# A change to a kernel

A Trainium2 kernel in raw Bass. Each change is traced through the code before it is run; then its result is given, and at the end why.

## The inputs

From the reference program:

~~~python
D_MODEL = 2048
BATCH = 1
SEQ = 256
DEPTH = 1
CHUNK = 64
EPS = 1e-6
S5_GROUPS = 32
S5_GROUP_DIM = 16
S5_WIDTH = S5_GROUPS * S5_GROUP_DIM
S5_STATE = 64
S5_DT_MIN = 1e-3
S5_DT_MAX = 1e-1
HG_HEADS = 6
HG_DK = 128
HG_DV = 128
HG_KEY_WIDTH = HG_HEADS * HG_DK
HG_WIDTH = HG_HEADS * HG_DV
ML_HEADS = 4
ML_DH = 192
ML_WIDTH = ML_HEADS * ML_DH
ML_CONV = 4
MIX_WIDTH = S5_WIDTH + HG_WIDTH + ML_WIDTH
N_BRANCH = 3
FFN_DIM = 5632
FFN_CONV = 3
IN_WIDTHS = (S5_WIDTH,
             HG_KEY_WIDTH, HG_KEY_WIDTH,
             HG_WIDTH, HG_WIDTH,
             ML_WIDTH, ML_WIDTH, ML_WIDTH,
             ML_HEADS, ML_HEADS,
             N_BRANCH * D_MODEL)
IN_TOTAL = 12040
_first_inputs = first_inputs
_narrow_inputs = first_inputs
MLA_HEADS = 8
Q_LORA = 512
KV_LORA = 512
QK_NOPE = 128
QK_ROPE = 64
V_DIM = 128
ROPE_THETA = 10000.0
Q_BLOCK = 128
DIL_HEADS = 8
DIL_DIM = 128
DIL_PATTERNS = ((128, 1), (512, 4), (2048, 16))
DIL_BLOCK = 64
N_BRANCH_2 = 2
def setup_inputs(seed=0):
    out = dict(first_inputs(seed))
    for name, value in second_inputs(seed + 1).items():
        if name != "x":
            out[name + "_2"] = value
    return out
def setup_inputs(seed=0):
    import zlib
    import numpy as np
    out = dict(_drawn_inputs(seed))
    spreads = {}
    factors = {'g_mix_2': 8.0,
     'b_gate_2': 8.0,
     'g_cq_2': 8.0,
     'w_uq_2': 8.0,
     'g_ckv_2': 8.0,
     'w_ukv_2': 6.286,
     'g_q_nope_2': 8.0,
     'g_q_rope_2': 8.0,
     'g_k_nope_2': 8.0,
     'g_k_rope_2': 8.0,
     'g_q_dil_2': 64.0,
     'g_k_dil_2': 64.0,
     'w_o_mla_2': 6.285,
     'g_ffn_2': 29.765}
    for name, (base, spread) in spreads.items():
        noise = np.random.default_rng([zlib.crc32(name.encode()), seed]).standard_normal(out[name].shape)
        drawn = base * np.exp(spread * noise) if base else spread * noise
        out[name] = __import__('jax').numpy.asarray(drawn.astype(out[name].dtype))
    for name, factor in factors.items():
        out[name] = (out[name] * factor).astype(out[name].dtype)
    return out
~~~

## The kernel

This version passes the check below. Parts that the changes do not touch are left out, as marked.

~~~python
from contextlib import ExitStack
import numpy as np
import concourse.bass as bass
from concourse import mybir
F32 = mybir.dt.float32
R32 = mybir.dt.float32r
I32 = mybir.dt.int32
ALU = mybir.AluOpType
ACT = mybir.ActivationFunctionType
AX = mybir.AxisListType
P = 128
T = 256
TB = T // P
D = 2048
KT = D // P
EPS = 1e-6
RING = 4
UNIT = KT * P
# ... lines 19 to 28 left out
FF = 5632
FF_TILES = FF // P
DOWN = FF_TILES // 4
H_GROUPS = [(0, 2), (2, 4), (4, 8), (8, 12), (12, 16)]
H_POOL = 3
SPLIT_UP = 34
# ... lines 35 to 47 left out
VAT, _n = {}, 0
for _name, _w in VEC:
    VAT[_name] = _n
    _n += _w
VCOLS = _n
# ... lines 53 to 61 left out
class Count:
    def __init__(self, sem):
        self.sem, self.base, self.i, self.per, self.k = sem, 0, None, 0, 0
    def add(self, n=1):
        self.k += n
    def value(self):
        if self.i is None or self.per == 0:
            return self.base + self.k
        return self.i * self.per + (self.base + self.k)
    def enter(self, i, per):
        self.base, self.k, self.i, self.per = self.base + self.k, 0, i, per
    def leave(self, rounds):
        assert self.k == self.per, (self.k, self.per)
        self.base, self.k, self.i, self.per = self.base + self.per * rounds, 0, None, 0
class Units:
    def __init__(self, landed, rounded, lowered, consumed, drained):
        self.pos = 0
        self.landed, self.rounded, self.lowered, self.consumed, self.drained = (
            [Count(s) for s in sems] for sems in (landed, rounded, lowered, consumed, drained))
    def next(self, drained=True, split=False):
        s = self.pos % RING
        self.pos += 1
        self.landed[s].add(16)
        before, free = self.consumed[s].value(), self.drained[s].value()
        self.consumed[s].add()
        if split:
            self.rounded[s].add()
            self.lowered[s].add()
        if drained:
            self.drained[s].add()
        return s, self.landed[s].value(), before, self.consumed[s].value(), free
    def enter(self, i, turns=1, drained=1, split=0):
        self.turns = turns
        for counts, per in ((self.landed, 16), (self.rounded, split), (self.lowered, split),
                            (self.consumed, 1), (self.drained, drained)):
            for c in counts:
                c.enter(i, per * turns)
    def leave(self, n):
        self.pos += (n - 1) * self.turns * RING
        for c in self.landed + self.rounded + self.lowered + self.consumed + self.drained:
            c.leave(n)
    def skip(self, n, drained=True, split=False):
        for _ in range(n):
            self.next(drained, split)
# ... lines 106 to 115 left out
def build(nc, t, out):
    with ExitStack() as ctx:
        def sb(name, shape, dt=F32):
            return ctx.enter_context(nc.sbuf_tensor(name, shape, dt))
        def alias(name, base, shape, at=0):
            return nc.alloc_sbuf_tensor_at(name, shape, R32, offset=base + at * T * 4)
        ring = sb("ring", [P, RING, UNIT])
        ring_base = nc.sbuf_base - RING * UNIT * 4
        xT = sb("xT", [P, KT, T])
        hT = sb("hT", [P, KT, T])
        hT_base = nc.sbuf_base - KT * T * 4
        vec = sb("vec", [P, VCOLS])
# ... lines 128 to 130 left out
        ones = sb("ones", [P, P])
# ... lines 132 to 136 left out
        xms = sb("xms", [P, T])
        xrs = sb("xrs", [P, T])
        xtmp = sb("xtmp", [P, T])
        ARENA = nc.sbuf_bytes_remaining // 4 // 16 * 16
        arena = sb("arena", [P, ARENA])
        arena_base = nc.sbuf_base - ARENA * 4
        def tiles(at, n):
            assert at + n * T <= ARENA, (at + n * T, ARENA)
            return arena[:, at:at + n * T].rearrange("p (k t) -> p k t", t=T)
        w_low = alias("w_low", ring_base, [P, RING, UNIT])
        w_high = alias("w_high", arena_base, [P, RING, UNIT], 94)
# ... lines 148 to 155 stand in the diff
        MT = tiles(0, M_TILES)
        VN = arena[:, 34 * T:46 * T].rearrange("p (b h c) -> p b h c", b=TB, c=P)
        G = tiles(46 * T, 48)
# ... lines 159 to 176 left out
        ACTS = tiles(0, FF_TILES)
        cv = tiles(126 * T, 4)
        P2 = tiles(0, 26)
        VD = arena[:, 26 * T:34 * T].rearrange("p (b h c) -> p b h c", b=TB, c=P)
        G2 = tiles(34 * T, 32)
# ... lines 182 to 192 left out
        bank = [ctx.enter_context(nc.psum_tensor(f"bank{i}", [P, 2, T], F32)) for i in range(8)]
        bank_row = [b[:].rearrange("p a t -> p (a t)") for b in bank]
        def sem(name):
            return ctx.enter_context(nc.semaphore(name))
# ... lines 197 to 199 left out
        consumed = [sem(f"unit_consumed{s}") for s in range(RING)]
        drained = [sem(f"bank_drained{s}") for s in range(RING)]
# ... lines 202 to 205 left out
        dve_chain, act_chain = sem("dve_chain"), sem("act_chain")
        norm_squared, norm_summed = sem("norm_squared"), sem("norm_summed")
        norm_mean, norm_rooted, norm_done = sem("norm_mean"), sem("norm_rooted"), sem("norm_done")
# ... lines 209 to 222 left out
        lb_arg, lb_exp = sem("hg_bound_arg"), sem("hg_bound_exp")
        s5_arg, s5_fn = sem("s5_arg"), sem("s5_function")
        s5_fed, s5_in, s5_states = sem("s5_fed"), sem("s5_input_kept"), sem("s5_states")
# ... lines 226 to 235 stand in the diff
        at_turned, at_pt, at_out, at_kept = sem("at_turned"), sem("at_pt"), sem("at_out"), sem("at_kept")
        at_bias, at_sum = sem("at_bias"), sem("at_biased")
        block = ctx.enter_context(nc.Block())
        def v(name, n=0, rows_=P):
            c = VAT[name] + n
            return vec[0:rows_, c:c + 1]
# ... lines 242 to 246 left out
            return pick[:, part, HEADS - 1 - h:2 * HEADS - 1 - h]
        def each_tile(sq, n):
            return [[(picked(k), sq[:, k])] for k in range(n)]
# ... lines 250 to 255 stand in the diff
                [(picked(h, 1 + a // 64 if b - a < P else 0), MSQ[:, k]) for k, a, b, _ in PIECES[h]]
                for h in range(ML)]),
            dict(src=HO, sq=HSQ, rows=HG, groups=each_tile(HSQ, HG), n=P),
            dict(src=xT, sq=hT, ms=xms, rs=xrs, groups=x_tiles(), n=D),
# ... lines 260 to 274 left out
        def _(sp):
            units = Units(landed, rounded, lowered, consumed, drained)
            for g in range(4):
                sp.dma_start(xT[:, 4 * g:4 * g + 4], t["xT"][:, 4 * g:4 * g + 4]).then_inc(x_landed[g], 16)
            sp.dma_start(vec[:], t["vec"]).then_inc(vec_landed, 16)
            def load(src, cols=UNIT):
                s, _, before, _, _ = units.next(False)
# ... lines 282 to 330 left out
        def _(pe):
# ... lines 332 to 336 left out
            def mm(o, lhsT, rhs, first=True, last=True):
                return nc.tensor.matmul(o, lhsT, rhs, start=first, stop=last)
# ... lines 339 to 348 left out
            def unit_split(body):
                s, _, _, _, free = units.next(split=True)
                pe.wait_ge(lowered[s], units.lowered[s].value())
                if not isinstance(free, int) or free > 0:
                    pe.wait_ge(drained[s], free)
                body(s).then_inc(consumed[s], 1)
# ... lines 355 to 360 left out
            def rounds_split(n, body):
                with pe.Fori(0, n) as i:
                    units.enter(i, split=1)
                    for j in range(RING):
                        unit_split(body)
                units.leave(n)
# ... lines 367 to 371 left out
            def project_split(high, low, waits=None):
                def body(s):
                    for k in range(KT):
                        if waits:
                            waits(k)
                        last = mm3(bank[s][:, 0], s, k, high[:, k], low[:, k], k == 0, k == KT - 1)
                    return last
                return body
            splits = [0]
            def after_norm(high, low):
                n = splits[0]
                splits[0] += 1
                def waits(k):
                    for g, (first, _) in enumerate(H_GROUPS):
                        if k == first and g < H_POOL:
                            pe.wait_ge(h_lowered_pool, H_POOL * n + g + 1)
                        elif k == first:
                            pe.wait_ge(h_lowered_vector, (len(H_GROUPS) - H_POOL) * n + g - H_POOL + 1)
                unit_split(project_split(high, low, waits))
# ... lines 391 to 394 left out
            def tokens(odd, high, low):
                banks = units.token_banks(odd)
                for s in banks:
                    pe.wait_ge(drained[s], units.drained[s].value())
                for q, kept in enumerate(units.token_flags(odd)):
                    s, _, _, _, _ = units.next(kept, True)
                    pe.wait_ge(lowered[s], units.lowered[s].value())
                    for b in range(TB):
                        o, tok = bank_row[banks[b]], slice(b * P, (b + 1) * P)
                        for j in range(4):
                            k, c = 4 * q + j, slice(512 * j, 512 * (j + 1))
                            mm(o, high[:, k, tok], w_high[:, s, c], k == 0, False)
                            mm(o, high[:, k, tok], w_low[:, s, c], False, False)
                            last = mm(o, low[:, k, tok], w_high[:, s, c], False, k == KT - 1)
                    last.then_inc(consumed[s], 1)
# ... lines 410 to 416 stand in the diff
                if n["src"] is xT:
                    x_sums[0] += 4
                    for k, (one, sq) in enumerate(n["groups"][0]):
                        if k % 2 == 0:
                            pe.wait_ge(x_paired, x_sums[0] - 3 + k // 2)
# ... lines 422 to 428 stand in the diff
                        last = mm(bank[4][0:HEADS, 0], one, sq, k == 0, k == len(parts) - 1)
                    last.then_inc(norm_summed, 1)
                    return
                for g, parts in enumerate(n["groups"]):
                    for k, (one, sq) in enumerate(parts):
                        last = mm(bank[4 + g // 2][:, g % 2], one, sq, k == 0, k == len(parts) - 1)
                last.then_inc(norm_summed, 1)
# ... lines 436 to 443 left out
            def rows_back():
                pe.wait_ge(norm_done, norm[0])
            def banks_back():
                pe.wait_ge(norm_mean, norm[0])
            def down(acts_before):
                pe.wait_ge(acts_lowered, acts_before + SPLIT_UP)
                with pe.Fori(0, 8) as i:
                    units.enter(i, turns=2, drained=0, split=1)
                    for c in down_free:
                        c.enter(i, 1)
                    for b in range(2):
                        pe.wait_ge(down_drained[b], down_free[b].value())
                        down_free[b].add()
                        for q in range(4):
                            s, _, _, _, _ = units.next(False, split=True)
# ... lines 459 to 587 left out
            last.then_inc(consumed[s], 1)
# ... lines 589 to 594 left out
            last.then_inc(consumed[s], 1)
            Y = [MT[:, U0 + k] for k in range(4)] + [HQ[:, k] for k in range(6)] + [MT[:, O0 + k] for k in range(6)]
            def branches(s):
                for o, lo, hi in ((bank[s][:, 0], 0, 4), (bank[s][:, 1], 4, 10), (bank[4 + s][:, 0], 10, 16)):
                    for k in range(lo, hi):
                        last = mm(o, ring[:, s, k * P:(k + 1) * P], Y[k], k == lo, k == hi - 1)
                return last
            pe.wait_ge(s5_done, 1)
# ... lines 603 to 611 stand in the diff
            down(0)
            sum_squares()
            banks_back()
            sum_squares()
# ... lines 616 to 624 left out
            def latent(src):
                def body(s):
                    for o in range(4):
                        for k in range(4):
                            c = (o * 4 + k) * P
                            last = mm(bank[s if o < 2 else 4 + s][:, o % 2], ring[:, s, c:c + P], src[:, k],
                                      k == 0, k == 3)
                    return last
# ... lines 633 to 693 left out
            def branches2(s):
                for half, y in enumerate((OA, QD)):
                    for k in range(HEADS):
                        c = (half * HEADS + k) * P
                        last = mm(bank[s][:, half], ring[:, s, c:c + P], y[:, k], k == 0, k == HEADS - 1)
                return last
            pe.wait_ge(at_kept, 2 * HEADS)
# ... lines 701 to 709 stand in the diff
            drained_all()
            down(SPLIT_UP + 1)
        @block.scalar
        def _(act):
            units = Units(landed, rounded, lowered, consumed, drained)
            chain = Count(act_chain)
            norm = [0]
            A = nc.scalar.activation
            def link(ins):
                ins.then_inc(act_chain, 1)
                chain.add()
                act.wait_ge(act_chain, chain.value())
            def drain(body):
                s, _, _, there, _ = units.next()
                act.wait_ge(consumed[s], there)
                body(s).then_inc(drained[s], 1)
            def rounds(n, body, split=0):
                with act.Fori(0, n) as i:
                    units.enter(i)
                    if split:
                        ahead.enter(i, drained=0, split=1)
# ... lines 731 to 737 left out
            ahead = Units(landed, rounded, lowered, consumed, drained)
            def round_weights(cols):
                s, there, _, _, _ = ahead.next(False, split=True)
                act.wait_ge(landed[s], there)
                A(w_high[:, s, 0:cols], ring[:, s, 0:cols], ACT.Copy).then_inc(rounded[s], 1)
            def round_rounds(n, cols):
                with act.Fori(0, n) as i:
                    ahead.enter(i, drained=0, split=1)
                    for j in range(RING):
                        round_weights(cols)
                ahead.leave(n)
            splits = [0]
            def round_input(high):
                for g, (a, b) in enumerate(H_GROUPS):
                    act.wait_ge(h_scaled, len(H_GROUPS) * splits[0] + g + 1)
                    A(high[:, a:b], hT[:, a:b], ACT.Copy).then_inc(h_rounded, 1)
                splits[0] += 1
            def tokens(dst, g, split):
                banks = units.token_banks(g % 2 == 1)
                for kept in units.token_flags(g % 2 == 1):
                    s, _, _, there, _ = units.next(kept, True)
                    if split:
                        round_weights(UNIT)
                act.wait_ge(consumed[s], there)
# ... lines 762 to 782 stand in the diff
                n = NORMS[norm[0]]
                norm[0] += 1
                if norm[0] > 1:
                    if norm[0] - 1 == 5:
                        act.wait_ge(norm_summed, 5)
                    else:
                        act.wait_ge(norm_done, norm[0] - 1)
                if n["src"] is xT:
                    for g in range(4):
                        c = slice(4 * g, 4 * g + 4)
                        if norm[0] == 1:
                            act.wait_ge(x_landed[g], 16)
                        if norm[0] - 1 == 5:
                            act.wait_ge(x_scaled, g + 1)
                        A(hT[:, c], xT[:, c], ACT.Square).then_inc(x_squared, 1)
                    return
                A(n["sq"], n["src"], ACT.Square).then_inc(norm_squared, 1)
            def root():
                n = NORMS[norm[0] - 1]
                act.wait_ge(norm_mean, norm[0])
                if "rows" in n:
                    m, r = xms[0:n["rows"]], xrs[0:n["rows"]]
                else:
                    m, r = ((n[k][:] if n[k] in (xms, xrs) else n[k]) for k in ("ms", "rs"))
                A(r, m, ACT.Sqrt).then_inc(norm_rooted, 1)
            def drained_all():
                for s, n in units.all_drained():
                    act.wait_ge(s, n)
# ... lines 811 to 838 left out
            def gates(at, n):
                def body(s, m):
                    if isinstance(m, int):
                        return A(G[:, at + m], bank[s][:, 0], ACT.Sigmoid)
                    return A(G[:, bass.ds(m + at, 1)], bank[s][:, 0:1], ACT.Sigmoid)
# ... lines 844 to 851 left out
            for dst, scale in ((QH, 1.0), (KH, ML_DH ** -0.5)):
                s, _, _, there, _ = units.next(False)
# ... lines 854 to 892 left out
            _s, _, _, last_fed, _ = units.next(False)
            for n in range(S5_STATES):
                if n < S5_STATES - 1:
                    act.wait_ge(s5_fed, n + 1)
                else:
                    act.wait_ge(consumed[_s], last_fed)
                A(SR[:, n], bank[4 + n % 4][:, 0], ACT.Copy, scale=s5c[:, 11, n:n + 1])
                A(SI[:, n], bank[4 + n % 4][:, 1], ACT.Copy, scale=s5c[:, 11, n:n + 1]).then_inc(s5_scaled, 1)
# ... lines 901 to 908 left out
            s, _, _, there, _ = units.next(False)
            act.wait_ge(consumed[s], there)
# ... lines 911 to 954 stand in the diff
            for j in range(AHEAD):
                round_weights(UNIT)
            skip(16, kept=False)
            for b in range(2):
                act.wait_ge(down_drained[b], 1 + KT // 2)
# ... lines 960 to 965 left out
            for j in (24, 25):
                round_weights(UNIT)
                drain(lambda s: A(P2[:, j], bank[s][:, 0], ACT.Copy))
            drained_all()
# ... lines 970 to 977 left out
            def two_banks(a, b):
                def body(s):
                    A(a, bank[s][:], ACT.Copy)
                    return A(b, bank[4 + s][:], ACT.Copy)
                return body
            def tokens(j):
                def body(s):
                    A(VM[:, 0, 4 * j:4 * j + 4].rearrange("p h c -> p (h c)"), bank_row[s], ACT.Copy)
                    return A(VM[:, 1, 4 * j:4 * j + 4].rearrange("p h c -> p (h c)"), bank_row[4 + s], ACT.Copy)
# ... lines 987 to 1003 left out
            for h in range(2 * HEADS):
                e, p = ES[h % 2], PS[h % 2]
                if h == HEADS:
                    for g in (0, 1):
                        A(BS[g], band[:, 0:2], ACT.Copy, scale=SLOPES[g]).then_inc(at_bias, 1)
# ... lines 1009 to 1011 left out
                if h < HEADS:
                    for b in range(TB):
                        last = A(e[:, b], bank[4 + h % 2][:, b], ACT.Exp, bias=small[:, h % 2, 2 + b:3 + b],
                                 scale=192 ** -0.5, accum_out=small[:, h % 2, 4 + b:5 + b])
# ... lines 1016 to 1019 left out
                if HEADS <= h < 2 * HEADS - 2:
                    A(BS[h % 2], band[:, 0:2], ACT.Copy, scale=SLOPES[h + 2 - HEADS]).then_inc(at_bias, 1)
# ... lines 1022 to 1024 left out
                act.wait_ge(at_turned, h + 1)
                if h >= 2:
                    act.wait_ge(at_out, h - 1)
# ... lines 1028 to 1064 stand in the diff
        @block.vector
        def _(dve):
            V = nc.vector
            units = Units(landed, rounded, lowered, consumed, drained)
            chain = Count(dve_chain)
            norm = [0]
            M, ADD, SUB, MAX, MIN = ALU.mult, ALU.add, ALU.subtract, ALU.max, ALU.min
            def link(ins):
                ins.then_inc(dve_chain, 1)
                chain.add()
                dve.wait_ge(dve_chain, chain.value())
            def stt(o, a, s, b, op0=M, op1=M, **kw):
                return V.scalar_tensor_tensor(out=o, in0=a, scalar=s, in1=b, op0=op0, op1=op1, **kw)
            def tt(o, a, b, op=M):
                return V.tensor_tensor(o, a, b, op)
            ahead = Units(landed, rounded, lowered, consumed, drained)
            def lower_weights(cols):
                s, _, _, _, _ = ahead.next(False, split=True)
                dve.wait_ge(rounded[s], ahead.rounded[s].value())
                tt(w_low[:, s, 0:cols], ring[:, s, 0:cols], w_high[:, s, 0:cols].bitcast(F32), SUB)\
                    .then_inc(lowered[s], 1)
            def lower_rounds(n, cols):
                with dve.Fori(0, n) as i:
                    ahead.enter(i, drained=0, split=1)
# ... lines 1089 to 1092 left out
            def normalise_split(gain, high, low):
                rs = reciprocal_root()
# ... lines 1095 to 1109 left out
                V.tensor_copy(xtmp[:, 0:1], rs[:, 0:1]).then_inc(norm_done, 1)
            paired = [0]
            def pair(g):
                paired[0] += 1
                dve.wait_ge(x_squared, paired[0])
                tt(hT[:, 4 * g:4 * g + 2], hT[:, 4 * g:4 * g + 2], hT[:, 4 * g + 2:4 * g + 4], ADD)\
# ... lines 1116 to 1122 stand in the diff
                    lower_weights(UNIT)
                norm[0] += 1
                dve.wait_ge(norm_summed, norm[0])
                G_ = len(n["groups"])
                one = n["ms"] is xms
                ms, rs = (n["ms"][:], n["rs"][:]) if one else (n["ms"], n["rs"])
# ... lines 1129 to 1134 left out
                dve.wait_ge(norm_rooted, norm[0])
# ... lines 1136 to 1143 left out
            def row_factors():
# ... lines 1145 to 1148 left out
                ms, rs, tmp = xms[0:n["rows"]], xrs[0:n["rows"]], xtmp[0:n["rows"]]
# ... lines 1150 to 1159 left out
            def final_norm():
                rs = reciprocal_root()
# ... lines 1162 to 1169 left out
            def drained_all():
                for s, n in units.all_drained():
                    dve.wait_ge(s, n)
            def skip(n, kept=True):
                units.skip(n * RING, kept)
# ... lines 1175 to 1435 left out
            s, _, _, there, _ = units.next(False)
            dve.wait_ge(consumed[s], there)
            for f in range(S5_TILES):
                link(stt(GA[:, f], MT[:, U0 + f], v("s5_d", f), bank[4 + f][:, 0], M, ADD))
                last = tt(GA[:, f], GA[:, f], bank[4 + f][:, 1], SUB)
            last.then_inc(s5_pre, 1)
# ... lines 1442 to 1458 stand in the diff
                    chain.enter(i, per)
                    body(i)
                units.leave(n)
                chain.leave(n)
            def gated(parts):
                def body(i):
                    for j in range(RING):
                        s, _, _, there, _ = units.next()
                        if i is None and j >= RING - AHEAD:
# ... lines 1468 to 1474 stand in the diff
                            gate = g[:, bass.ds(n + at, 1)]
                            if m == 0:
                                link(tt(o, gate, x))
                            else:
                                link(tt(tmp, gate, x))
                                last = tt(o, o, tmp, ADD)
                                if m < len(parts) - 1:
# ... lines 1482 to 1489 stand in the diff
                        for q in range(4):
                            s, _, _, there, _ = units.next(False)
                            if cols[4 * b + q]:
                                lower_weights(cols[4 * b + q])
                        dve.wait_ge(consumed[s], there)
# ... lines 1495 to 1497 left out
                with dve.Fori(0, 7) as i:
                    units.enter(i, turns=2, drained=0)
                    ahead.enter(i, turns=2, drained=0, split=1)
# ... lines 1501 to 1504 left out
            def merge(parts):
                body = gated(parts)
                looped(3, (2 * len(parts) - 2) * RING, body)
# ... lines 1508 to 1546 stand in the diff
            final_norm()
            dve.wait_ge(norm_done, 5)
            normalise_split("g_mix", in2_high, in2_low)
# ... lines 1550 to 1553 left out
            drained_all()
            for src, gain in ((CQ, "g_cq"), (CKV, "g_ckv")):
                rs = reciprocal_root()
                for k in range(4):
                    last = stt(src[:, k], src[:, k], v(gain, k), rs[:, 0])
                last.then_inc(norm_done, 1)
            units.skip_tokens(2)
            units.skip(7)
            drained_all()
# ... lines 1563 to 1577 left out
            rs = reciprocal_root()
# ... lines 1579 to 1587 left out
            rs = reciprocal_root()
# ... lines 1589 to 1596 left out
            dve.wait_ge(norm_done, 14)
            for h in range(2 * HEADS):
# ... lines 1599 to 1601 left out
                if h < HEADS:
                    link(V.tensor_reduce(m[:, 0:2], s[:], axis=AX.X, op=MAX))
                    V.tensor_scalar(m[:, 2:4], m[:, 0:2], -(192 ** -0.5), None, M).then_inc(at_max, 1)
                    dve.wait_ge(at_exp, h + 1)
                else:
# ... lines 1607 to 1611 left out
                    V.tensor_scalar(m[:, 2:4], m[:, 0:2], -1.0, None, M).then_inc(at_max, 1)
# ... lines 1613 to 1616 left out
                link(V.reciprocal(m[:, 4:6], m[:, 4:6]))
                for b in range(TB):
                    last = V.tensor_scalar(e[:, b], e[:, b], m[:, 4 + b:5 + b], None, M)
# ... lines 1620 to 1644 stand in the diff
            ahead = Units(landed, rounded, lowered, consumed, drained)
            splits, merged, acts = [0], Count(merged_rounded), Count(acts_rounded)
            def lower(low, whole, high):
                return nc.gpsimd.tensor_tensor(low, whole, high.bitcast(F32), ALU.subtract)
            def lower_input(high, low):
                for g in range(H_POOL):
                    c = slice(*H_GROUPS[g])
# ... lines 1652 to 1664 stand in the diff
                    acts.enter(i, 1)
                    acts.add()
                    pool.wait_ge(acts_rounded, acts.value())
                    c = bass.ds(i, 1)
                    lower(acts_low[:, c], ACTS[:, c], acts_high[:, c]).then_inc(acts_lowered, 1)
                acts.leave(SPLIT_UP)
                acts.add()
                pool.wait_ge(acts_rounded, acts.value())
                lower(acts_low[:, SPLIT_UP:], ACTS[:, SPLIT_UP:], acts_high[:, SPLIT_UP:]).then_inc(acts_lowered, 1)
            def lower_weights():
                s, _, _, _, _ = ahead.next(False, split=True)
                pool.wait_ge(rounded[s], ahead.rounded[s].value())
# ... lines 1677 to 1692 stand in the diff
    import concourse.bacc as _bacc
    from concourse.bass_utils import run_bass_kernel_spmd as _run
# ... lines 1695 to 1726 left out
        for n, (_, lo, hi, e) in enumerate(PIECES[h]):
# ... lines 1728 to 1760 left out
    vec = np.zeros((P, VCOLS), np.float32)
    def put(name, cols, rows=P):
# ... lines 1763 to 1822 left out
~~~

## The check

Each version is built for the chip and then run in the instruction-level simulator with its race detector on. The run must end, and the outputs must be finite and agree with the reference within bounds. A version can fail by a data race, a semaphore race, a deadlock, NaN or inf, wrong values, a read of memory that it has not written, or a refusal by the build. The simulator fills memory that was never written with NaN and refuses most reads of bytes that still belong to an earlier tile.

## Change 1, to the kernel above

~~~diff
--- before.py
+++ after.py
@@ -148,8 +148,8 @@
         h_low = alias("h_low", hT_base, [P, KT, T])
         mix_high, mix_low = (alias(f"mix_{n}", arena_base, [P, KT, T], a) for n, a in (("high", 46), ("low", 62)))
         in2_high, in2_low = (alias(f"in2_{n}", arena_base, [P, KT, T], a) for n, a in (("high", 34), ("low", 50)))
-        out_high = alias("out_high", arena_base, [P, KT, T], 28)
-        out2_high = alias("out2_high", arena_base, [P, KT, T], 18)
+        out_high, out_low = (alias(f"out_{n}", arena_base, [P, KT, T], a) for n, a in (("high", 28), ("low", 46)))
+        out2_high, out2_low = (alias(f"out2_{n}", arena_base, [P, KT, T], a) for n, a in (("high", 18), ("low", 34)))
         up_high = alias("up_high", arena_base, [P, KT, T], 78)
         acts_low = alias("acts_low", arena_base, [P, FF_TILES, T], 0)
         acts_high = alias("acts_high", arena_base, [P, FF_TILES, T], 44)
@@ -226,10 +226,12 @@
         s5_scaled, s5_tabled = sem("s5_input_scaled"), sem("s5_turns_made")
         s5_pre, s5_gelu = sem("s5_pre"), sem("s5_gelu")
         s5_gate, s5_done = sem("s5_gate"), sem("s5_done")
-        silu_pair, ff_done = sem("silu_pair"), sem("ff_act_done")
+        silu_pair, ff_done, conv_made = sem("silu_pair"), sem("ff_act_done"), sem("ff_conv_made")
         h_scaled, h_rounded = sem("h_scaled"), sem("h_rounded")
         h_lowered_pool, h_lowered_vector = sem("h_lowered_by_pool"), sem("h_lowered_by_vector")
         merged_rounded, merged_lowered = sem("merged_rounded"), sem("merged_lowered")
+        raw_rounded, raw_lowered = sem("raw_rounded"), sem("raw_lowered")
+        raw_squared, raw_summed = sem("raw_squared"), sem("raw_squares_summed")
         acts_rounded, acts_lowered = sem("acts_rounded"), sem("acts_lowered")
         down_drained = [sem(f"down_drained{b}") for b in range(2)]
         at_scored, at_max, at_exp, at_p = sem("at_scored"), sem("at_max"), sem("at_exp"), sem("at_p")
@@ -250,6 +252,7 @@
         blk32, ident, causal = cst[:, 0], cst[:, 1], cst[:, 2]
         def spread(h, n):
             return ident[0:n, h:h + 1].broadcast_to([n, P])
+        squares = [xrs, xtmp]
         NORMS = [
             dict(src=xT, sq=hT, ms=xms, rs=xrs, groups=x_tiles(), n=D),
             dict(src=HH, sq=MSQ, rows=ML, n=ML_DH, groups=[
@@ -410,7 +413,17 @@
             def drained_all():
                 for s, n in units.all_drained():
                     pe.wait_ge(s, n)
-            x_sums = [0]
+            raws = [0]
+            def raw_unit(high, low):
+                n = raws[0]
+                raws[0] += 1
+                def waits(k):
+                    pe.wait_ge(raw_lowered, KT * n + k + 1)
+                unit_split(project_split(high, low, waits))
+                norm[0] += 1
+                pe.wait_ge(raw_summed, (KT - 1) * raws[0])
+                mm(bank[4][:, 0], ones[:], xms[:]).then_inc(norm_summed, 1)
+            x_sums, other_sums = [0], [0]
             def sum_squares():
                 n = NORMS[norm[0]]
                 norm[0] += 1
@@ -422,7 +435,8 @@
                         last = mm(bank[4][:, 0], one, sq, k == 0, k == 7)
                     last.then_inc(norm_summed, 1)
                     return
-                pe.wait_ge(norm_squared, norm[0] - x_sums[0] // 4)
+                other_sums[0] += 1
+                pe.wait_ge(norm_squared, other_sums[0])
                 if "rows" in n:
                     parts = [x for parts in n["groups"] for x in parts]
                     for k, (one, sq) in enumerate(parts):
@@ -603,9 +617,8 @@
             rounds(4, branches)
             drained_all()
             pe.wait_ge(merged_lowered, KT)
-            rounds_split(4, project_split(out_high, h_low))
-            sum_squares()
-            after_norm(up_high, h_low)
+            rounds_split(4, project_split(out_high, out_low))
+            raw_unit(up_high, h_low)
             for j in range(3):
                 unit_split(project_split(up_high, h_low))
             rounds_split(21, project_split(up_high, h_low))
@@ -701,9 +714,8 @@
             rounds(4, branches2)
             drained_all()
             pe.wait_ge(merged_lowered, 2 * KT)
-            rounds_split(4, project_split(out2_high, h_low))
-            sum_squares()
-            after_norm(up_high, h_low)
+            rounds_split(4, project_split(out2_high, out2_low))
+            raw_unit(up_high, h_low)
             for j in range(3):
                 unit_split(project_split(up_high, h_low))
             rounds_split(21, project_split(up_high, h_low))
@@ -762,21 +774,34 @@
                 for b in range(TB):
                     A(dst[:, b, 4 * g:4 * g + 4].rearrange("p h c -> p (h c)"), bank_row[banks[b]],
                       ACT.Copy).then_inc(drained[banks[b]], 1)
-            def round_merged(n, high):
+            def round_merged(n, high, whole):
                 s, _, _, _, free = units.next()
                 act.wait_ge(drained[s], free + 1)
-                A(high[:, bass.ds(n, 1)], hT[:, bass.ds(n, 1)], ACT.Copy).then_inc(merged_rounded, 1)
-            def merge(high):
+                A(high[:, bass.ds(n, 1)], whole[:, bass.ds(n, 1)], ACT.Copy).then_inc(merged_rounded, 1)
+            def merge(high, whole):
                 with act.Fori(0, 3) as i:
                     units.enter(i)
                     for j in range(RING):
-                        round_merged(i * RING + j, high)
+                        round_merged(i * RING + j, high, whole)
                 units.leave(3)
                 ahead.skip(units.pos + RING - ahead.pos, False)
                 for j in range(RING):
                     if j >= RING - AHEAD:
                         round_weights(UNIT)
-                    round_merged(3 * RING + j, high)
+                    round_merged(3 * RING + j, high, whole)
+            raws = [0]
+            def round_raw(gain):
+                base = raws[0]
+                raws[0] += 1
+                norm[0] += 1
+                for n in range(KT):
+                    round_weights(UNIT)
+                    s, _, _, _, free = units.next()
+                    act.wait_ge(drained[s], free + 1)
+                    A(up_high[:, n], xT[:, n], ACT.Copy, scale=v(gain, n)).then_inc(raw_rounded, 1)
+                    if n >= 2:
+                        act.wait_ge(raw_summed, (KT - 1) * base + max(n - 2, 1))
+                    A(squares[n % 2][:], xT[:, n], ACT.Square).then_inc(raw_squared, 1)
             def skip(n, turns=1, kept=True):
                 units.skip(n * RING * turns, kept)
             def square():
@@ -911,44 +936,48 @@
             for f in range(S5_TILES):
                 last = A(MT[:, U0 + f], bank[4 + f // 2][:, f % 2], ACT.Sigmoid, bias=v("b_glu", f))
             last.then_inc(s5_gate, 1)
-            merge(out_high)
-            round_rounds(4, UNIT)
-            skip(4)
-            drained_all()
-            square()
-            root()
-            round_input(up_high)
-            acts = Count(ff_done)
+            merge(out_high, G)
+            round_raw("ffn_norm")
+            acts, convs = Count(ff_done), Count(conv_made)
             def round_act(n):
                 A(acts_high[:, bass.ds(n, 1)], ACTS[:, bass.ds(n, 1)], ACT.Copy).then_inc(acts_rounded, 1)
-            def conv_round(i, cols, split):
+            def pair_round(i, cols, split, convolved, first=False):
                 for j in range(2):
                     s, _, _, _, free = units.next()
                     round_weights(cols[2 * j])
+                    if first and j == 0:
+                        root()
                     round_weights(cols[2 * j + 1])
-                    act.wait_ge(drained[s], free + 1)
+                    if convolved:
+                        convs.add()
+                        act.wait_ge(conv_made, convs.value())
+                    else:
+                        act.wait_ge(drained[s], free + 1)
                     A(cv[:, 2 * j], cv[:, 2 * j], ACT.Silu).then_inc(silu_pair, 1)
                     units.next()
                     acts.add()
                     if split:
                         act.wait_ge(ff_done, acts.value())
                         round_act(i * 2 + j)
-            def conv_rounds(first, n, split):
+            def pair_rounds(first, n, split, convolved):
                 with act.Fori(0, n) as i:
                     units.enter(i)
                     ahead.enter(i, drained=0, split=1)
                     acts.enter(i, 2)
-                    conv_round(i + first if first else i, [UNIT] * RING, split)
+                    convs.enter(i, 2 if convolved else 0)
+                    pair_round(i + first, [UNIT] * RING, split, convolved)
                 units.leave(n)
                 ahead.leave(n)
                 acts.leave(n)
-            def last_acts():
+                convs.leave(n)
+            def feed_forward(convolved):
+                pair_round(0, [UNIT] * RING, True, convolved, first=True)
+                pair_rounds(1, SPLIT_UP // 2 - 1, True, convolved)
+                pair_rounds(SPLIT_UP // 2, 21 - SPLIT_UP // 2, False, convolved)
+                pair_round(21, [UNIT] * 2 + [DOWN * P] * 2, False, convolved)
+                act.wait_ge(ff_done, acts.value())
                 A(acts_high[:, SPLIT_UP:], ACTS[:, SPLIT_UP:], ACT.Copy).then_inc(acts_rounded, 1)
-            conv_rounds(0, SPLIT_UP // 2, True)
-            conv_rounds(SPLIT_UP // 2, 21 - SPLIT_UP // 2, False)
-            conv_round(21, [UNIT] * 2 + [DOWN * P] * 2, False)
-            act.wait_ge(ff_done, FF_TILES)
-            last_acts()
+            feed_forward(True)
             round_rounds(15, DOWN * P)
             for j in range(2):
                 round_weights(DOWN * P)
@@ -1028,37 +1057,9 @@
                 A(p, bank[6][:], ACT.Copy).then_inc(at_pt, 1)
                 act.wait_ge(at_out, h + 1)
                 A((OA if h < HEADS else QD)[:, h % HEADS], bank[7][:, 0], ACT.Copy).then_inc(at_kept, 1)
-            merge(out2_high)
-            round_rounds(4, UNIT)
-            skip(4)
-            drained_all()
-            square()
-            root()
-            round_input(up_high)
-            def gate_round(i, cols, split):
-                for j in range(2):
-                    s, _, _, there, _ = units.next()
-                    su, _, _, _, used = units.next()
-                    round_weights(cols[2 * j])
-                    act.wait_ge(consumed[s], there)
-                    act.wait_ge(drained[su], used)
-                    A(cv[:, 2 * j], bank[s][:, 0], ACT.Silu).then_inc(drained[s], 1)
-                    round_weights(cols[2 * j + 1])
-                    if split:
-                        act.wait_ge(drained[su], used + 1)
-                        round_act(i * 2 + j)
-            def gate_rounds(first, n, split):
-                with act.Fori(0, n) as i:
-                    units.enter(i)
-                    ahead.enter(i, drained=0, split=1)
-                    gate_round(i + first if first else i, [UNIT] * RING, split)
-                units.leave(n)
-                ahead.leave(n)
-            gate_rounds(0, SPLIT_UP // 2, True)
-            gate_rounds(SPLIT_UP // 2, 21 - SPLIT_UP // 2, False)
-            gate_round(21, [UNIT] * 2 + [DOWN * P] * 2, False)
-            drained_all()
-            last_acts()
+            merge(out2_high, G2)
+            round_raw("g_ffn")
+            feed_forward(False)
             round_rounds(15, DOWN * P)
             for j in range(2):
                 round_weights(DOWN * P)
@@ -1116,7 +1117,7 @@
                     .then_inc(x_paired, 1)
             def reciprocal_root():
                 n = NORMS[norm[0]]
-                if n["src"] is xT and norm[0] != 5:
+                if n["src"] is xT and norm[0] in (0, 4):
                     for g in range(4):
                         pair(g)
                 if norm[0] == 0:
@@ -1442,17 +1443,6 @@
             units.next(False)
             dve.wait_ge(s5_gate, 1)
             tt(MT[:, U0:U0 + 4], MT[:, U0:U0 + 4], GA).then_inc(s5_done, 1)
-            def rounds_split(n, body):
-                with dve.Fori(0, n) as i:
-                    units.enter(i)
-                    ahead.enter(i, drained=0, split=1)
-                    for j in range(RING):
-                        s, _, _, there, _ = units.next()
-                        lower_weights(UNIT)
-                        dve.wait_ge(consumed[s], there)
-                        body(s, i * RING + j).then_inc(drained[s], 1)
-                units.leave(n)
-                ahead.leave(n)
             def looped(n, per, body):
                 with dve.Fori(0, n) as i:
                     units.enter(i)
@@ -1468,7 +1458,7 @@
                             lower_weights(UNIT)
                         dve.wait_ge(consumed[s], there)
                         n = (3 if i is None else i) * RING + j
-                        o = hT[:, bass.ds(n, 1)]
+                        o = parts[0][0][:, bass.ds(n + parts[0][1], 1)]
                         tmp = xtmp[:].rearrange("p (k t) -> p k t", k=1)
                         for m, (g, at, b, half) in enumerate(parts):
                             x = bank[b + s][:, half:half + 1]
@@ -1482,8 +1472,35 @@
                                     link(last)
                         last.then_inc(drained[s], 1)
                 return body
-            def add_residual(s, n):
-                return tt(xT[:, bass.ds(n, 1)], xT[:, bass.ds(n, 1)], bank[s][:, 0:1], ADD)
+            raws = [0]
+            def lower_raw(n, gain):
+                dve.wait_ge(raw_rounded, KT * raws[0] + n + 1)
+                stt(h_low[:, n], xT[:, n], v(gain, n), up_high[:, n].bitcast(F32), M, SUB).then_inc(raw_lowered, 1)
+            def sum_raw(n):
+                if n == 0:
+                    return
+                dve.wait_ge(raw_squared, KT * raws[0] + n + 1)
+                if n > 1:
+                    dve.wait_ge(raw_summed, (KT - 1) * raws[0] + n - 1)
+                tt(xms[:], squares[0][:] if n == 1 else xms[:], squares[n % 2][:], ADD).then_inc(raw_summed, 1)
+            def residual_raw(gain):
+                for n in range(KT):
+                    s, _, _, there, free = units.next()
+                    lower_weights(UNIT)
+                    dve.wait_ge(consumed[s], there)
+                    tt(xT[:, n], xT[:, n], bank[s][:, 0], ADD).then_inc(drained[s], 1)
+                    if n:
+                        lower_raw(n - 1, gain)
+                        sum_raw(n - 1)
+                    if n == KT - 1:
+                        dve.wait_ge(drained[s], free + 1)
+                lower_raw(KT - 1, gain)
+                sum_raw(KT - 1)
+                raws[0] += 1
+            def raw_root():
+                rs = reciprocal_root()
+                V.tensor_copy(xtmp[:, 0:1], rs[:, 0:1]).then_inc(norm_done, 1)
+                dve.wait_ge(norm_done, norm[0])
             def down(after):
                 def turn(i, cols):
                     for b in range(2):
@@ -1508,39 +1525,56 @@
                 ahead.skip(units.pos + RING - ahead.pos, False)
                 body(None)
             merge([(G, 0, 0, 0), (G, 16, 0, 1), (G, 32, 4, 0)])
-            rounds_split(4, add_residual)
-            drained_all()
-            normalise_split("ffn_norm", up_high, h_low)
-            pairs = Count(silu_pair)
-            def conv_pairs(i, cols):
+            residual_raw("ffn_norm")
+            pairs, convs = Count(silu_pair), Count(conv_made)
+            def convolved(n, half, o, s):
+                def w(c):
+                    return vec[:, bass.ds(n * 4 + (VAT["ffn_conv"] + c), 1)]
+                x = xtmp[:]
+                tt(x, bank[s][:, 0], xrs[:]).then_inc(drained[s], 1)
+                dve.wait_ge(drained[s], units.drained[s].value())
+                link(V.tensor_scalar(o, x, w(2), w(3), M, ADD))
+                link(stt(o[:, 1:], x[:, 0:T - 1], w(1), o[:, 1:], M, ADD))
+                last = stt(o[:, 2:], x[:, 0:T - 2], w(0), o[:, 2:], M, ADD)
+                if half == 0:
+                    last.then_inc(conv_made, 1)
+                    convs.add()
+                    dve.wait_ge(conv_made, convs.value())
+                else:
+                    link(last)
+            def scaled(n, half, o, s):
+                tt(o, bank[s][:, 0], xrs[:]).then_inc(drained[s], 1)
+                if half:
+                    dve.wait_ge(drained[s], units.drained[s].value())
+            def pair_round(i, cols, made, first=False):
                 for j in range(2):
                     for half in range(2):
-                        s, _, _, there, free = units.next()
+                        s, _, _, there, _ = units.next()
                         lower_weights(cols[2 * j + half])
+                        if first and 2 * j + half == 0:
+                            raw_root()
                         dve.wait_ge(consumed[s], there)
-                        n = i * RING + (2 * j + half)
-                        o, x = cv[:, 2 * j + half], bank[s][:, 0]
-                        def w(c):
-                            return vec[:, bass.ds(n * 4 + (VAT["ffn_conv"] + c), 1)]
-                        link(V.tensor_scalar(o, x, w(2), w(3), M, ADD))
-                        link(stt(o[:, 1:], x[:, 0:T - 1], w(1), o[:, 1:], M, ADD))
-                        stt(o[:, 2:], x[:, 0:T - 2], w(0), o[:, 2:], M, ADD).then_inc(drained[s], 1)
-                    dve.wait_ge(drained[s], free + 1)
+                        made(i * RING + (2 * j + half), half, cv[:, 2 * j + half], s)
                     pairs.add()
                     dve.wait_ge(silu_pair, pairs.value())
                     tt(ACTS[:, bass.ds(i * 2 + j, 1)], cv[:, 2 * j:2 * j + 1], cv[:, 2 * j + 1:2 * j + 2])\
                         .then_inc(ff_done, 1)
-            with dve.Fori(0, 21) as i:
-                units.enter(i)
-                ahead.enter(i, drained=0, split=1)
-                chain.enter(i, 8)
-                pairs.enter(i, 2)
-                conv_pairs(i, [UNIT] * RING)
-            units.leave(21)
-            ahead.leave(21)
-            chain.leave(21)
-            pairs.leave(21)
-            conv_pairs(21, [UNIT] * 2 + [DOWN * P] * 2)
+            def feed_forward(made, links):
+                pair_round(0, [UNIT] * RING, made, first=True)
+                with dve.Fori(0, 20) as i:
+                    units.enter(i)
+                    ahead.enter(i, drained=0, split=1)
+                    chain.enter(i, links)
+                    pairs.enter(i, 2)
+                    convs.enter(i, 2 if made is convolved else 0)
+                    pair_round(i + 1, [UNIT] * RING, made)
+                units.leave(20)
+                ahead.leave(20)
+                chain.leave(20)
+                pairs.leave(20)
+                convs.leave(20)
+                pair_round(21, [UNIT] * 2 + [DOWN * P] * 2, made)
+            feed_forward(convolved, 10)
             down(UNIT)
             for b in range(2):
                 dve.wait_ge(down_drained[b], 1 + KT // 2)
@@ -1620,25 +1654,8 @@
                 last.then_inc(at_p, 1)
             skip(5)
             merge([(G2, 0, 0, 0), (G2, 16, 0, 1)])
-            rounds_split(4, add_residual)
-            drained_all()
-            normalise_split("g_ffn", up_high, h_low)
-            def gate_pairs(i, cols):
-                for j in range(2):
-                    lower_weights(cols[2 * j])
-                    lower_weights(cols[2 * j + 1])
-                    sg, _, _, _, gate_free = units.next()
-                    s, _, _, there, _ = units.next()
-                    dve.wait_ge(consumed[s], there)
-                    dve.wait_ge(drained[sg], gate_free + 1)
-                    tt(ACTS[:, bass.ds(i * 2 + j, 1)], cv[:, 2 * j:2 * j + 1], bank[s][:, 0:1]).then_inc(drained[s], 1)
-            with dve.Fori(0, 21) as i:
-                units.enter(i)
-                ahead.enter(i, drained=0, split=1)
-                gate_pairs(i, [UNIT] * RING)
-            units.leave(21)
-            ahead.leave(21)
-            gate_pairs(21, [UNIT] * 2 + [DOWN * P] * 2)
+            residual_raw("g_ffn")
+            feed_forward(scaled, 0)
             down(0)
         @block.gpsimd
         def _(pool):
@@ -1652,13 +1669,13 @@
                     pool.wait_ge(h_rounded, len(H_GROUPS) * splits[0] + g + 1)
                     lower(low[:, c], hT[:, c], high[:, c]).then_inc(h_lowered_pool, 1)
                 splits[0] += 1
-            def lower_merged(high):
+            def lower_merged(high, low, whole):
                 with pool.Fori(0, KT) as i:
                     merged.enter(i, 1)
                     merged.add()
                     pool.wait_ge(merged_rounded, merged.value())
                     c = bass.ds(i, 1)
-                    lower(h_low[:, c], hT[:, c], high[:, c]).then_inc(merged_lowered, 1)
+                    lower(low[:, c], whole[:, c], high[:, c]).then_inc(merged_lowered, 1)
                 merged.leave(KT)
             def lower_acts():
                 with pool.Fori(0, SPLIT_UP) as i:
@@ -1677,16 +1694,14 @@
                 lower(w_low[:, s], ring[:, s], w_high[:, s]).then_inc(lowered[s], 1)
             lower_input(mix_high, mix_low)
             ahead.skip(22, False, split=True)
-            lower_merged(out_high)
-            lower_input(up_high, h_low)
+            lower_merged(out_high, out_low, G)
             for n, split in ((24, True), (2 + 24 + 1 + 24 + 2 + 16, False), (16 + 88 + 64 + 26, True)):
                 ahead.skip(n, False, split)
             lower_acts()
             lower_input(in2_high, in2_low)
             for j in range(8):
                 lower_weights()
-            lower_merged(out2_high)
-            lower_input(up_high, h_low)
+            lower_merged(out2_high, out2_low, G2)
             lower_acts()
 _OUT = (P, KT, T)
 def kernel(**inputs):
~~~

### Trace

1. Hunks in order.
- Aliases: `out_low` at arena tile 46 and `out2_low` at 34, the starts of `G` and `G2`.
- New semaphores `conv_made`, `raw_*`; `squares = [xrs, xtmp]`.
- PE: `raw_unit` replaces `sum_squares` and `after_norm` twice and writes `bank[4][:, 0]` from `xms`; `other_sums` counts `norm_squared`.
- ACT: `merge` reads `G`/`G2`; `round_raw` writes `up_high` and `squares`; one `feed_forward` for both layers.
- DVE: `reciprocal_root` calls `pair` only at norms 0 and 4; merge output into `G`/`G2`; `residual_raw`, `raw_root`, `convolved`, `scaled`.
- Pool: `lower_merged` lowers in place; two `lower_input(up_high, h_low)` removed.

2. Merge in place. DVE writes `G[n]` (tile 46+n) from gates n, 16+n, 32+n, with links between the steps; gate n is read only by trip n. ACT reads `G[n]` after `drained[s] >= free + 1`. Pool overwrites it as `out_low[n]` after `merged_rounded`, which the ACT copy increments. PE waits `merged_lowered >= KT`. `out_high` is tiles 28..43, apart from 46..61. Layer 2: `out2_high` 18..33, `out2_low` 34..49, `G2` 34..65. The chain is complete.

3. `up_high` (tiles 78..93) overlaps gates `G[32..47]`. ACT writes `up_high[0]` after `drained[s]` of the first out unit, which DVE increments after a `consumed` wait on a unit behind `merged_lowered >= 16`. Every gate read precedes that.

4. Weight lookahead. ACT formerly ran `round_rounds(4, UNIT)`, 16 calls; `round_raw` makes 16 `round_weights` calls. DVE makes 16 `lower_weights` as before. With `ahead` leading by AHEAD units (value left out; the closing `[DOWN * P] * 2` columns fit 2), trip n rounds unit n+2, whose slot was freed by unit n-2. ACT's trip n-1 waited `drained` of unit n-1, so no cycle forms there.

5. `round_raw` against `residual_raw`, base 0. `sum_raw(m)` makes `raw_summed` equal m, for m = 1..15.
- ACT n=0, 1 write `xrs`, `xtmp`. Earlier DVE use of `xtmp` in merge precedes `drained` of the last merged unit, which `round_merged` waited on.
- `sum_raw(1)` waits `raw_squared >= 2` and reads `xrs` + `xtmp`.
- ACT n=2 overwrites `xrs`: waits `raw_summed >= max(0,1) = 1`. n=3 overwrites `xtmp`: needs 1. n=8 overwrites `xrs`, last read by `sum_raw(6)`: waits 6. n=15 waits 13.
- Cycle? `sum_raw(m)` runs in DVE trip m+1 and needs ACT trip m, which needs the residual of trip m and `sum_raw(m-2)`. Both are earlier. DVE trip n's `lower_weights` needs the first instruction of ACT trip n, which follows ACT trip n-1, needing residual n-1 and `sum_raw(n-3)`, done in trip n-2. Progress holds.
- `xms` read-after-write on DVE: wait `raw_summed >= n-1`. `xT[n]` read in `lower_raw(n)`: ordered via `raw_rounded`, from ACT's copy that waited for the residual.
- Layer 2 bases: 16 for `raw_rounded`, `raw_squared`, `raw_lowered`; 15 for `raw_summed`; PE waits 15 then 30. These agree on all three engines.

6. Values. `up_high = round(g·x)`, `h_low = g·x − up_high`; `scale=v(gain, n)` is a `[128,1]` pointer, legal on ACTIVATE. The factor `xrs` varies along tokens, the free axis of `bank[s][:, 0]`, so applying it after the projection is exact algebra, and `convolved` applies it before the taps. `ones` contracted with `xms` gives the full sum on all partitions; `xms` holds all 16 squares. The body of `x_tiles()` is left out. `h_low` aliases `hT`; merge no longer writes `hT`, and `lower_raw` writes all 16 tiles before PE's `raw_lowered` waits pass.

7. Norm counters. NORMS has xT at index 0 and 3, so the ffn norm is index 3 and `norm[0]` becomes 4 on PE (`raw_unit`), ACT (`round_raw`) and DVE (`reciprocal_root`). `final_norm` is index 4, paired; index 5 unpaired in `reciprocal_root` as before; the last xT norm loses its pairing, as it loses its squares. PE `x_sums`: 4 at index 0, 8 at index 4, 12 at index 5. ACT `x_squared` and DVE `paired` drop by the same 4. The pairing for index 5 sits in lines left out. `other_sums` counts non-xT norms, equal to the old `norm[0] - x_sums[0] // 4`. `splits` drops one on PE, ACT and Pool; the DVE counter is in left-out lines of `normalise_split`, whose call also goes.

8. `raw_root` cycle. DVE lowers unit F2, then waits `norm_summed >= 4`. PE gets there after F0 (lowered earlier, `raw_lowered` 16, `raw_summed` 15). ACT does `round_weights` for F2, then `root()` waiting `norm_mean`. No loop closes. Is `xrs` free for ACT's Sqrt? `sum_raw(14)` read it, ordered through `raw_summed` 15, `norm_summed`, `norm_mean`. `xms` is rewritten only after `norm_summed`. The `xtmp[:, 0:1]` write is followed by `dve.wait_ge(norm_done, norm[0])` before `convolved` writes `xtmp`. Bank 4: its last reader is the merge, earlier than `merged_lowered`; PE writes F1.. into banks 0..3 while DVE reads bank 4, a different bank.

9. `convolved`. Links per round: half 0 two, half 1 three, twice: 10, matching `chain.enter(i, 10)`; `convs` 2 per round on both engines. `xtmp` rewrite: half 0 ends on a `conv_made` wait, half 1 on a link. PSUM is read once, by `tt`, one PSUM input. `cv[0]` rewrite in round i+1: the product of pair j=0 in round i reads it; no DVE wait on `ff_done` exists. While `split` holds, ACT waits `ff_done` for j=0 before its later `round_weights` and Silu j=1, which DVE awaits. In unsplit rounds the order rests on later DVE completions (`drained`, links) on a FIFO queue, which DVE waits on, several ops after that product. For `cv[2]`, the same via the next round's waits. ACT's in-place Silu follows `conv_made`; the previous product precedes that increment in the DVE queue.

10. `scaled`. Half 0 increments `drained[s]`; ACT waits `free + 1` for that first unit, then Silu. Half 1 waits its own `drained`. The product waits `silu_pair`. Rewriting `cv[0]` next round comes after the j=1 half 1 `drained` wait and `silu_pair`, later completions than the j=0 product. For `cv[2]`, the next round's j=0 half 1 wait intervenes. Each unit's `drained` now gets exactly one DVE increment, matching `Units.next`.

11. `ff_done`: layer 1 reaches 44, layer 2 now increments to 88; ACT's `acts` carries over and waits 88. Rounds: 1 + 16 + 4 + 1 = 22 on ACT, 1 + 20 + 1 on DVE. `ACTS` tiles 0..43 cover `out_high`/`out2_low`, first written after F0, when the out units are consumed.

12. Removed `drained_all`: ACT's per-unit `drained` waits in `round_raw` cover all 16 units; DVE's last trip waits `free + 1`. In layer 2, ACT's first write of `xrs` follows a residual `drained` far behind the last attention norm.

13. Weighing. No count disagrees, no cycle forms, and no certain fault appears. The riskiest new access is the reuse of `xrs`/`xtmp` as square buffers, closed by `act.wait_ge(raw_summed, (KT - 1) * base + max(n - 2, 1))`; next is the `cv` rewrite in unsplit rounds, which rests on later DVE completions. The version is expected to pass.

Verdict before the run: it passes the check (chance of passing: 77 in 100).

### Result

The version passed the check. It also gave the right result on a Trainium2 chip.

## Why change 1 passed

A near version failed with a data race:

~~~text
RaceCondition: Single-core race (core 0)
WRITE(xtmp) without proper synchronization with prior op READ(xtmp) which is DVE instruction #713, but this WRITE is only synchronized with DVE instructions through #712.
[cut]
~~~

From that version to this one:

~~~diff
--- before.py
+++ after.py
@@ -1527,5 +1527,5 @@
             merge([(G, 0, 0, 0), (G, 16, 0, 1), (G, 32, 4, 0)])
             residual_raw("ffn_norm")
-            pairs = Count(silu_pair)
+            pairs, convs = Count(silu_pair), Count(conv_made)
             def convolved(n, half, o, s):
                 def w(c):
@@ -1539,4 +1539,6 @@
                 if half == 0:
                     last.then_inc(conv_made, 1)
+                    convs.add()
+                    dve.wait_ge(conv_made, convs.value())
                 else:
                     link(last)
@@ -1565,4 +1567,5 @@
                     chain.enter(i, links)
                     pairs.enter(i, 2)
+                    convs.enter(i, 2 if made is convolved else 0)
                     pair_round(i + 1, [UNIT] * RING, made)
                 units.leave(20)
@@ -1570,4 +1573,5 @@
                 chain.leave(20)
                 pairs.leave(20)
+                convs.leave(20)
                 pair_round(21, [UNIT] * 2 + [DOWN * P] * 2, made)
             feed_forward(convolved, 10)
~~~

The tightest place is `xtmp`, which `convolved` now uses as scratch for both halves of a pair. Each call begins with the write `tt(x, bank[s][:, 0], xrs[:])` and ends with `stt(o[:, 2:], x[:, 0:T - 2], w(0), o[:, 2:], M, ADD)`, which reads `xtmp`. Half 1 ends on `link(last)`. Half 0 increments `conv_made` instead, so only `dve.wait_ge(conv_made, convs.value())` orders that last read before half 1's write.

The near version lacks this wait. Its message reports a write of `xtmp` synchronized through #712 but not with the read #713. The message does not name the lines, but the diff fixes them: the added wait is on the final `stt` of half 0, which reads `xtmp` directly after the second linked instruction, so these are #713 and #712, and the write is half 1's `tt`. `convs.enter(i, 2 if made is convolved else 0)` keeps the wait value right in the loop: two increments a round, 44 over 22 rounds.

The deciding rule comes from the message and the added wait: for the race detector, a DVE instruction that overwrites bytes it does not itself read needs a wait or an explicit drain that covers an earlier DVE read of the same bytes; queue order alone does not count. The Trainium skill, "VectorE: DVE Perf Modes", measures stale data for same-engine read-after-write only. This pair is write-after-read, and no chip run of the near version is shown.

The trace in hindsight. The forecast was right. Step 9 decided it: "half 0 ends on a `conv_made` wait, half 1 on a link" names the line that the near version lacks. Step 13 ranked the square buffers and the `cv` rewrite as riskiest and omitted this access. Three details are off, none deciding. Step 5 names `sum_raw(m-2)` and `sum_raw(n-3)` for every trip, but ACT trip 2 waits for `sum_raw(1)`, done in DVE trip 2, which still precedes DVE trip 3. Step 7 says `splits` drops one, but two calls go on each of PE, ACT and Pool, one before the `in2_high` split and one after it. Step 11 says `ACTS` covers `out2_low`, but tiles 0..43 overlap only 34..43 of its 34..49; they cover `out2_high` (18..33) whole. Steps 4, 6 and 7 rested on left-out lines (`AHEAD`, `x_tiles()`, the pairing for index 5, `normalise_split`), as did step 8 for the mean and root inside `reciprocal_root`. The doubt over the `cv` rewrite in unsplit rounds is settled for the race detector, which reported nothing, and the chip run gave the right result.

To carry over. When a same-engine chain wait is replaced by an increment of a semaphore meant for another engine, check that the issuing engine still waits on that instruction or on a later compute instruction of its own, directly or through another engine's increment that follows such a wait, or drains, before it overwrites bytes of a scratch buffer that the instruction reads and the overwriting one does not itself read, and that the wait's counter advances per loop round.
